# A change to a kernel

A Trainium2 kernel in raw Bass. Each change is traced through the code before it is run; then its result is given, and at the end why.

## The inputs

From the reference program:

~~~python
D_MODEL = 1024
BATCH = 1
SEQ = 128
DEPTH = 2
DEC_BATCH = 1
DEC_SEQ = 128
PAST_LEN = 128
GRID_W = 64
N_BRANCH = 4
BR_W = D_MODEL // N_BRANCH
MLA_HEADS = 4
MLA_NOPE = 64
MLA_ROPE = 32
MLA_QK = MLA_NOPE + MLA_ROPE
MLA_V = BR_W // MLA_HEADS
MLA_Q_LORA = 256
MLA_KV_LORA = 128
SC_W = BR_W
SC_K = 3
NA_HEADS = 4
NA_HD = BR_W // NA_HEADS
NA_W = NA_HEADS * NA_HD
NA_WIN_R = 8
NA_WIN_C = 16
CF_W = BR_W
CF_K = 31
D_FF = 3584
N_EXPERTS = 8
TOP_K = 2
D_FF_E = 3584
N_DENSE = (DEPTH + 1) // 2
N_MOE = DEPTH // 2
ROPE_THETA = 10000.0
EPS = 1e-6
Q_BLOCK = 128
DENSE_SWEEP_KEYS = 2048
_S1 = MLA_Q_LORA
_S2 = _S1 + MLA_KV_LORA + MLA_ROPE
_S3 = _S2 + 3 * SC_W
_S4 = _S3 + 3 * NA_W
_S5 = _S4 + 2 * CF_W
IN_COLS = _S5 + N_BRANCH * D_MODEL
IN_SPLITS = (_S1, _S2, _S3, _S4, _S5)
kernel_name = 'hybrid_diffusion_mla_natten_conv_step'
~~~

The reference program's inputs, by name, type and shape:

~~~text
x_prompt: float32 [1, 128, 1024]
x_sample: float32 [1, 128, 1024]
cache_mla_ckv: float32 [1, 2, 128, 128]
cache_mla_kpe: float32 [1, 2, 128, 32]
cache_na_k: float32 [1, 2, 128, 4, 64]
cache_na_v: float32 [1, 2, 128, 4, 64]
c: float32 [1, 1024]
c_ctx: float32 [1024]
w_ada: float32 [2, 1024, 6144]
b_ada: float32 [2, 6144]
g_norm1: float32 [2, 1024]
w_in: float32 [2, 1024, 6560]
g_qa: float32 [2, 256]
w_uq: float32 [2, 256, 384]
g_kva: float32 [2, 128]
w_ukv: float32 [2, 128, 512]
g_mla_q: float32 [2, 96]
g_mla_k: float32 [2, 96]
sc_w: float32 [2, 3, 256]
g_na_q: float32 [2, 64]
g_na_k: float32 [2, 64]
na_rpb: float32 [2, 4, 15, 31]
cf_w: float32 [2, 31, 256]
cf_b: float32 [2, 256]
cf_ln_g: float32 [2, 256]
cf_ln_b: float32 [2, 256]
w_br: float32 [2, 4, 256, 1024]
w_o: float32 [2, 1024, 1024]
g_norm2: float32 [2, 1024]
w_ff_gate: float32 [1, 1024, 3584]
w_ff_up: float32 [1, 1024, 3584]
w_ff_down: float32 [1, 3584, 1024]
w_router: float32 [1, 1024, 8]
w_e_gate: float32 [1, 8, 1024, 3584]
w_e_up: float32 [1, 8, 1024, 3584]
w_e_down: float32 [1, 8, 3584, 1024]
~~~

## The kernel

This version passes the check below. Parts that the changes do not touch are left out, as marked.

~~~python
import concourse.bass as bass
from concourse import mybir
from contextlib import ExitStack
F32 = mybir.dt.float32
F32R = mybir.dt.float32r
I32 = mybir.dt.int32
ALU = mybir.AluOpType
ACT = mybir.ActivationFunctionType
AX = mybir.AxisListType
P = 128
D = 1024
KT = D // P
TOK = 128
NT = 2 * TOK
DEPTH = 2
GRID_W = 64
# ... lines 17 to 24 left out
NEXP = 8
STRIP = 32
# ... lines 27 to 48 left out
RAW = 3
HALF = 2048
# ... lines 51 to 56 stand in the diff
K_COS, K_SIN = 640, 656
K_KEPT = 672
# ... lines 59 to 61 left out
M_TOK, M_SC, M_CF, M_GATE, M_BR, M_O, M_HALVES = 0, 5, 8, 10, 26, 30, 34
# ... lines 63 to 75 left out
STEPS = 2 * PAIRS + 1
# ... lines 77 to 104 left out
B_GATE, B_UP, B_TURN, B_Y, B_SIDE, B_LAST = 0, 1, 2, 3, 5, 7
B_LATE, B_LATE_UP = B_SIDE, B_SIDE + 1
UP_PARTS = (B_GATE, B_UP, B_LATE)
Y_PARTS = (B_Y, B_Y + 1, B_LAST)
# ... lines 109 to 118 stand in the diff
                               ("down", 2), ("gate", 5), ("down", 3), ("gate", 6)]):
    ADA_FF[2 * FFN.index((_k, _c))] = [(1, _n)]
ADA_MIX1 = [(1, 10), (1, 11)]
ADA_BANK = (7, 4, 5, 6, 7, 7, 4, 7, 4, 7, 4, 5) \
# ... lines 123 to 129 stand in the diff
def plan_slots():
    slots = []
    for l in range(DEPTH):
        h = 0
        for kind, i, n in MIXER:
# ... lines 135 to 144 left out
SLOTS = plan_slots()
SLOT_OF = []
# ... lines 147 to 149 left out
ADA_UNIT = []
MIX, FF = [[], []], []
# ... lines 152 to 161 left out
HALVES = len(SLOT_OF)
def units_before(H):
    return [ADA_UNIT.index(u) for u in ada_before(*ROLE[H])] if 0 <= H < HALVES else []
# ... lines 165 to 172 left out
def build(nc, x_prompt, x_sample, cache_mla_ckv, cache_mla_kpe, cache_na_k, cache_na_v, c, c_ctx,
# ... lines 174 to 177 left out
    with ExitStack() as ctx:
        def sb(name, shape, dt=F32):
            return ctx.enter_context(nc.sbuf_tensor(name, shape, dt))
        def sem(name):
            return ctx.enter_context(nc.semaphore(name))
        raw = sb("raw", [P, RAW, 2 * HALF])
# ... lines 184 to 188 left out
        ones = sb("ones", [P, P])
# ... lines 190 to 195 left out
        with ExitStack() as dense:
            whi = dense.enter_context(nc.sbuf_tensor("whi", [P, PIECES, PIECE], F32R))
            wlo = dense.enter_context(nc.sbuf_tensor("wlo", [P, PIECES, PIECE], F32R))
# ... lines 199 to 202 left out
            tokN = dense.enter_context(nc.sbuf_tensor("tokN", [P, 2, 768], F32))
# ... lines 204 to 222 left out
        ps = ctx.enter_context(nc.psum_tensor("ps", [P, 8, 512], F32))
# ... lines 224 to 228 left out
        sq = big[:, 0:2048].rearrange("p (k t) -> p k t", k=KT)
        hF = big[:, 2048:4096].rearrange("p (k t) -> p k t", k=KT)
        xtok = big[:, 0:2048].rearrange("p (g d) -> p g d", g=2)
# ... lines 232 to 234 left out
        cf = big[:, 7168:8192].rearrange("p (b t) -> p b t", b=4)
# ... lines 236 to 281 left out
        earlier = QTf[:, 256:320].rearrange("p (e f) -> p e f", e=NEXP)
# ... lines 283 to 290 left out
        both = qk[:, 528:528 + 2 * VIRT].rearrange("p (t e) -> p t e", t=2)
        tab = qk[:, 300:300 + 6 * (ITEMS + 1)].rearrange("p (q t i) -> p q t i", q=3, t=2)
        counts = qk[:, 400:408]
        pairs = qk[:, 410:474].rearrange("p (a e) -> p a e", a=NEXP)
        before = big[:, 2048:2048 + 64 * LEVELS * LEVELS].rearrange("p (a e) -> p a e", a=8 * LEVELS)
# ... lines 296 to 299 left out
        vals = qk[:, 740:740 + 6 * NEXP].rearrange("p (q t e) -> p q t e", q=3, t=2)
# ... lines 301 to 306 stand in the diff
         ada_used, v_turned, v_kept, x_turned, x_kept, ada_kept, ada_turned, mod_kept,
         sq_done, stat_done, ms_done, sd_done, hF_done, h_hi, h_lo, drained, xv_read,
         proj_read, pair_sum, merged_f, merged_hi, merged_lo, wo_read) = map(sem, (
             "hi_piece lo_piece piece_used consts_in x_in cond_in vrow_in small_in "
             "nacache_in cache_in router_in setup pool_pow dve_link cond_turned cond_th cond_ready bada_in "
             "ada_used v_turned v_kept x_turned x_kept ada_kept ada_turned mod_kept "
             "sq_done stat_done ms_done sd_done hF_done h_hi h_lo drained xv_read "
             "proj_read pair_sum merged_f merged_hi merged_lo wo_read").split())
        (stats_in, squared, qa_normed, na_ready, hank_in, bias_turned, bias_kept, latent_turned, latent_kept,
# ... lines 316 to 318 left out
         stored) = map(sem, (
# ... lines 320 to 324 left out
        (ff_sum, selg_done, counted, step_done, ff_act_done, ff_hid_done, ff_hi, ff_lo, ff_read, lg_done, h2_turned, h2_kept,
         mask_done, pos_done, tab_done, staged, sel_done, selT_t, selT_kept, xe_t, xe_kept,
         gate_done, up_done, part_done, up_parted, up_sum, e_hid, e_turn, e_kept, down_done, y_parted, y_first, y_kept, sc_fill,
         res_turned, res_kept, sc_gated, pair_exp, item_added, out_ready, y_stored, lg_kept, lg_turned, gap_done, xe_split) = map(sem, (
# ... lines 329 to 332 left out
        def cols(w, l, a, n):
            return w[l, :, a:a + n].rearrange("(k p) n -> p k n", p=P)
# ... lines 335 to 344 stand in the diff
                return (8, 256 if i else 512), cols(w_in, l, C_SC + 512 * i, 256 if i else 512)
            if kind == "cf":
                return (8, 512), cols(w_in, l, C_CF, 512)
            if kind == "gates":
                return (8, 512), cols(w_in, l, C_GATE + 512 * i, 512)
            if kind == "branch":
                return (8, 512), w_br[l].rearrange("n (k p) d -> p (n k) d", p=P)[:, :, 512 * i:512 * i + 512]
            if kind == "out":
                return (8, 512), cols(w_o, l, 512 * i, 512)
            if kind == "gate":
                return (8, 512), cols(w_ff_gate, 0, 512 * i, 512)
# ... lines 356 to 366 stand in the diff
            if kind == "down":
# ... lines 368 to 375 stand in the diff
        def e_load(kind, ch, i):
            j = E_LOADS.index((kind, ch))
            k = 8 if kind != "down" and ch == STEPS - 1 else 4
            return j, e_slot[e_place(j, i)].rearrange("p (k n) -> p k n", k=k)
        def split_piece(m):
# ... lines 381 to 383 left out
            buf = (2 * HALVES + m) % PIECES
            h, w = whi[:, buf, :], wlo[:, buf, :]
            if n is None:
                return j, slot[:, PIECE * r:PIECE * r + PIECE], h, w
# ... lines 388 to 394 stand in the diff
            return (1, 2, 5, 6)[m]
# ... lines 396 to 399 left out
        def _(sp):
# ... lines 401 to 417 stand in the diff
                    sp.wait_ge(lo_piece, 2 * HALVES + split_end(kind, ch))
                elif kind == "down":
                    sp.wait_ge(down_done, i * CHUNKS + (ch + 1))
                elif ch % 2 == 0 and ch < STEPS - 1:
                    sp.wait_ge(step_done, i * PAIRS + (ch // 2 + 1 - PAIRS))
                else:
                    sp.wait_ge(gate_done, i * CHUNKS + (ch + 1 - CHUNKS))
                    sp.wait_ge(up_done, i * CHUNKS + (ch + 1 - CHUNKS))
            def item_loads(e, i):
                for j, (kind, ch) in enumerate(E_LOADS):
                    if kind == "down":
                        src = w_e_down[0, bass.ds(e, 1), 512 * ch:512 * ch + 512, :]\
                            .rearrange("a (p k) n -> p (a k) n", p=P)
                    else:
                        w = w_e_gate if kind == "gate" else w_e_up
                        src = w[0, bass.ds(e, 1), :, 512 * ch:512 * ch + 512] if ch == STEPS - 1 else \
                            w[0, bass.ds(e, 1), :, 1024 * (ch // 2):1024 * (ch // 2) + 1024]
                        src = src.rearrange("a (p k) n -> p (a k) n", p=P)
                        if ch < STEPS - 1:
                            src = src[:, 4 * (ch % 2):4 * (ch % 2) + 4, :]
# ... lines 438 to 441 left out
                    elif i:
                        sp.wait_ge(piece_used, 2 * HALVES + SPLIT_PIECES)
                    elif j < RAW:
                        s = len(SLOTS) - RAW + j
                        sp.wait_ge(lo_piece, 2 * (FIRST_HALF[s] + SLOTS[s][3]))
                    elif j == RAW:
                        sp.wait_ge(piece_used, 2 * HALVES)
                    elif j == RAW + 2:
                        sp.wait_ge(stored, 64 * DEPTH)
                        sp.wait_ge(res_turned, 4)
                        sp.wait_ge(hF_done, 16)
# ... lines 453 to 455 left out
            sp.wait_ge(tab_done, 1)
# ... lines 457 to 462 left out
            for r in range(4):
                half = slice(512 * (r // 2), 512 * (r // 2) + 512)
                sp.wait_ge(out_ready, r + 1)
                sp.dma_start((y_prompt, y_sample)[r % 2][0, :, half], acc[:, r % 2, half]).then_inc(y_stored, 16)
            sp.wait_ge(y_stored, 64)
            sp.wait_ge(stored, 64 * DEPTH)
        @block.gpsimd
        def _(pool):
            pool.memset(cond32[:, :, :], 0.0).then_inc(setup, 1)
            pool.memset(ones[:, :], 1.0).then_inc(setup, 1)
            pool.memset(minus_half[:, :], -0.5).then_inc(setup, 1)
            pool.memset(scpad[:, :, :, :], 0.0).then_inc(setup, 1)
            pool.memset(cfpad[:, :, :, :], 0.0).then_inc(setup, 1)
# ... lines 476 to 486 left out
            for l in range(DEPTH):
                if l:
                    pool.wait_ge(piece_used, 2 * (MIX[l - 1][-1] + 1))
                else:
                    pool.wait_ge(ada_used, ADA_FIRST)
                for dst, src in ((wuq[:, :, :], w_uq[l].rearrange("(k p) n -> p k n", p=P)),
# ... lines 493 to 498 left out
                    pool.dma_start(dst, src).then_inc(small_in, 16)
                pool.dma_start(ckc, cache_mla_ckv[0, l]).then_inc(cache_in, 16)
                pool.dma_start(kpc, cache_mla_kpe[0, l]).then_inc(cache_in, 16)
                for rq in range(2):
                    for rk in range(2):
                        src = bass.AP(na_rpb.tensor, l * 1860 + (rk - rq + 7) * 31 + 15 - (GRID_W - 1),
# ... lines 505 to 507 left out
                if l == 0:
                    pool.wait_ge(v_turned, 2)
                    load_vectors(1)
                    pool.wait_ge(setup, 3)
# ... lines 512 to 541 left out
            pool.wait_ge(piece_used, 2 * (MIX[-1][-1] + 1))
# ... lines 543 to 545 left out
        def _(act):
            def flat2(a):
                return a.rearrange("p a b -> p (a b)")
# ... lines 549 to 556 stand in the diff
                act.activation(h, part, ACT.Copy).then_inc(hi_piece, 1)
            act.wait_ge(cond_turned, 1)
# ... lines 559 to 563 left out
            def square(p):
                act.activation(sq[:, 2 * p:2 * p + 2, :], xT[:, 2 * p:2 * p + 2, :], ACT.Square).then_inc(sq_done, 1)
# ... lines 566 to 573 stand in the diff
            def keep_vectors(m):
                dst, n = (badaT[:, m // 2, :], 48) if m % 2 else (vecT[:, m // 2, :], V_ROWS)
                act.wait_ge(v_turned, m + 1)
                act.activation(dst, ps[:, vector_bank(m), 0:n], ACT.Copy).then_inc(v_kept, 1)
            def keep_ada(a):
                act.wait_ge(ada_used, a + 1)
                if a >= 2:
                    act.wait_ge(ada_turned, a - 1)
                act.activation(ada_row(a), ps[:, ada_bank(a), :], ACT.Copy).then_inc(ada_kept, 1)
            def evac(l, f, dst, func=ACT.Copy, n=512, scale=1.0):
                act.wait_ge(piece_used, filled(l, f))
                act.activation(dst, ps[:, f % 4, 0:n], func, scale=scale).then_inc(drained, 1)
            def squares(dst, src, kept):
                act.wait_ge(drained, kept)
                act.activation(dst, src, ACT.Square).then_inc(squared, 1)
# ... lines 589 to 599 left out
            def exps(u, scale):
                act.wait_ge(max_done, u + 1)
                for s in range(3):
                    for h in range(HEADS):
                        b = HEADS * s + h
                        src = sbias[:, TOK * h:TOK * h + TOK] if u % 2 and s == 1 else \
# ... lines 606 to 613 left out
            def out_hi(u):
                act.wait_ge(o_turned, u + 1)
# ... lines 616 to 631 stand in the diff
                                       scale=vecT[:, l, V_QA + k:V_QA + k + 1]).then_inc(latent_kept, 1)
                    act.activation(ckvT, ps[:, 5, 0:384], ACT.Copy).then_inc(latent_kept, 1)
                if h == 4:
                    evac(l, 4, tokN[:, :, 512:768])
# ... lines 636 to 700 left out
            def ff_task(hh):
# ... lines 702 to 708 left out
                if kind == "up":
                    act.wait_ge(ff_hid_done, 2 * ch + q + 1)
                    if ch >= 2:
                        act.wait_ge(piece_used, ff_used("down", ch - 2))
# ... lines 713 to 719 left out
            def task(H):
                phase, l, n = ROLE[H]
                if phase == "mix":
# ... lines 723 to 742 stand in the diff
                    task(H - 1)
                    hi(H, 0)
                    norm_root(n)
                    hi(H, 1)
                else:
                    for c_ in range(2):
                        hi(H, c_)
# ... lines 750 to 756 stand in the diff
            norm_root(3)
            act.activation(small[:, 190:191], minus_half[:, :], ACT.Exp)
            def split_hi(m):
                j, part, h, _ = split_piece(m)
                act.wait_ge(e_landed[e_place(j, 0)], 16 * (j // FIRST_SLOTS + 1))
                act.wait_ge(piece_used, 2 * HALVES + m - PIECES + 1)
                act.activation(h, part, ACT.Copy).then_inc(hi_piece, 1)
            act.wait_ge(stored, 64 * DEPTH)
            for n, b in enumerate(RES_BANKS):
                t, half = res_part(n)
                dst = gate2[t] if n >= 4 else acc[:, t, :]
                act.wait_ge(res_turned, n + 1)
                act.activation(dst[:, 512 * half:512 * half + 512], ps[:, b, :], ACT.Copy).then_inc(res_kept, 1)
# ... lines 770 to 772 left out
            for n, b in enumerate((0, 2, 1, 3)):
                act.wait_ge(h2_turned, n + 1)
                half = slice(64 * (b % 2), 64 * (b % 2) + 64)
# ... lines 776 to 788 left out
            def first_expert(more):
                def silu(ch, bank, used):
                    act.wait_ge(piece_used, 2 * HALVES + used)
                    act.activation(e_gates[ch % 2][:, :], ps[:, bank, :], ACT.Silu).then_inc(up_parted, 1)
# ... lines 793 to 796 left out
                for q in range(STEPS):
# ... lines 798 to 805 left out
                    if q == 2:
                        act.wait_ge(selT_t, 1)
                        act.activation(selT[:, :], ps[:, B_LAST, 0:NT], ACT.Copy).then_inc(selT_kept, 1)
# ... lines 809 to 815 left out
            def experts(i, u, more):
                S = strips_of(i)
# ... lines 818 to 830 left out
                def lone_ready(ch):
                    at = 2 * STRIP * (ch % 2)
                    bank = lone_bank(ch)
# ... lines 834 to 911 left out
        def _(dve):
            links = [0]
            def link(ins):
                links[0] += 1
                ins.then_inc(dve_link, 1)
                dve.wait_ge(dve_link, links[0])
            tt, ts, stt = dve.tensor_tensor, dve.tensor_scalar, dve.scalar_tensor_tensor
            def lo(H, c_):
                part, h, w = piece(H, c_)
                dve.wait_ge(hi_piece, 2 * H + c_ + 1)
                tt(w, part, h.bitcast(F32), ALU.subtract).then_inc(lo_piece, 1)
            dve.wait_ge(cond_th, 1)
            dve.wait_ge(setup, 1)
# ... lines 925 to 927 left out
            def keep_modulation(a):
                l, c_ = ADA_UNIT[a]
                dve.wait_ge(ada_turned, a + 1)
                dve.wait_ge(v_kept, 2 * l + 2)
                groups = ps[:, ada_bank(a), :].rearrange("p (m j g) -> p m g j", m=4, j=4)[:, :, 0:2, :]
                m = modT[:, l, 4 * c_:4 * c_ + 4, :]
                link(dve.tensor_reduce(m, groups, AX.X, ALU.add))
                tt(m, m, badaT[:, l, 4 * c_:4 * c_ + 4].unsqueeze(2).to_broadcast([P, 4, 2]), ALU.add)\
                    .then_inc(mod_kept, 1)
            def norm_mean(n):
                dve.wait_ge(stat_done, n + 1)
                ts(rstd, ps[:, 0, 0:256], 1.0 / D, EPS, ALU.mult, ALU.add).then_inc(ms_done, 1)
            def norm_scale(n, k, count):
                l, s = divmod(n, 2)
                dve.wait_ge(mod_kept, (k // 2 + 2, 10, 16, 24)[n])
                at = (V_N2 if s else V_N1) + k
                link(stt(scaleT[:, s, k:k + count, :], modT[:, l, 24 * s + 8 + k:24 * s + 8 + k + count, :], 1.0,
                         vecT[:, l, at:at + count].unsqueeze(2).to_broadcast([P, count, 2]), ALU.add, ALU.mult))
            def norm_unit(k):
                return tt(hF[:, k:k + 2, :], xT[:, k:k + 2, :], rstd.unsqueeze(1).to_broadcast([P, 2, NT]), ALU.mult)
            def norm_modulate(n, k):
                l, s = divmod(n, 2)
                for kk in range(k, k + 2):
                    for g in range(2):
                        part = hF[:, kk, TOK * g:TOK * g + TOK]
                        ins = ts(part, part, scaleT[:, s, kk, g:g + 1], modT[:, l, 24 * s + kk, g:g + 1],
                                 ALU.mult, ALU.add)
                ins.then_inc(hF_done, 1)
            def norm_lo(n, k):
                dve.wait_ge(h_hi, 4 * n + k // 2 + 1)
                tt(hT_lo[:, k:k + 2, :], hF[:, k:k + 2, :], hT_hi[:, k:k + 2, :].bitcast(F32), ALU.subtract)\
                    .then_inc(h_lo, 1)
            def norm_root_inverse(n):
                dve.wait_ge(sd_done, n + 1)
                link(dve.reciprocal(rstd, rstd))
            def norm_apply(n, H=None):
# ... lines 964 to 967 left out
                for k in range(0, KT, 2):
                    if k + 2 < KT:
                        ins = norm_unit(k + 2)
                        if n < 3:
                            norm_lo(n, k)
                            if k == 0:
                                lo(H, 1)
                        link(ins)
# ... lines 976 to 996 stand in the diff
                dve.wait_ge(squared, 3 * l + 1)
# ... lines 998 to 1077 left out
            def softmax_max(u, scale):
# ... lines 1079 to 1087 left out
                for s in range(3):
                    src = sbias if u % 2 and s == 1 else ps[:, 5 + s, :]
# ... lines 1090 to 1113 left out
            def tap(l, pad, taps, row, k, tile):
                src = pad[:, tile, :, k:k + TOK]
# ... lines 1116 to 1129 left out
                tt(bc[:, 0:2, :], bc[:, 0:2, :], conv[:, :, :], ALU.mult).then_inc(b_ready, 1)
            def branch_d(l, first, last):
# ... lines 1132 to 1138 stand in the diff
                if h == 6:
                    na_stats(l)
                    head_norm(l, MIX[l][8])
                if h == 7:
# ... lines 1143 to 1145 left out
                    if l == 0:
                        dve.wait_ge(setup, 5)
# ... lines 1148 to 1220 left out
                if M_BR <= h < M_O:
                    for j in (2 * (h - M_BR), 2 * (h - M_BR) + 1):
                        dve.wait_ge(piece_used, 2 * MIX[l][h] + j % 2 + 1)
# ... lines 1224 to 1231 left out
                if M_O <= h:
                    dve.wait_ge(piece_used, 2 * (MIX[l][h] + 1))
# ... lines 1234 to 1240 left out
            def ff_task(hh):
# ... lines 1242 to 1255 left out
                if hh == FFN_HALVES - 1:
                    for j in range(KT):
                        if j == KT - 2:
                            dve.wait_ge(piece_used, ff_used("down", CHUNKS - 1))
# ... lines 1260 to 1268 left out
            def task(H):
                phase, l, n = ROLE[H]
                if phase == "mix":
# ... lines 1272 to 1287 stand in the diff
                    norm_mean(n)
                    lo(H, 0)
# ... lines 1290 to 1301 left out
            dve.tensor_copy(lg_row[0:NEXP, :], ps[0:NEXP, 0, 0:NT]).then_inc(lg_kept, 1)
# ... lines 1303 to 1338 left out
            def staged_select(n, src, S):
                dve.tensor_copy(stage, src).then_inc(staged, 1)
# ... lines 1341 to 1404 left out
            def add_scattered(i, done, parts=range(4), banks=SCATTER_BANKS):
                for r in parts:
                    half = slice(512 * (r // 2), 512 * (r // 2) + 512)
                    part = acc[:, r % 2, half]
# ... lines 1409 to 1415 left out
            def experts(i, u, more):
                S = strips_of(i)
# ... lines 1418 to 1491 left out
        def _(pe):
            mm = pe.matmul
# ... lines 1494 to 1499 left out
            def tok(g):
                return slice(TOK * g, TOK * g + TOK)
            def keep_busy(bank, count, at=0):
                for _ in range(count):
                    mm(ps[:, bank, at:at + 256], consts[:, K_UP:K_UP + P], consts[:, K_ID:K_ID + 256], start=True,
                       stop=True)
# ... lines 1506 to 1508 left out
            def turn_x():
                pe.wait_ge(x_in, 32)
                for b in range(4):
                    for k in (2 * b, 2 * b + 1):
                        for g in range(2):
                            a = 256 * (k % 2) + TOK * g
                            ins = turn(ps[:, b, a:a + TOK], xtok[:, g, P * k:P * k + P])
                    ins.then_inc(x_turned, 1)
# ... lines 1517 to 1523 left out
            def turn_ada(a):
                pe.wait_ge(ada_kept, a + 1)
                for q in range(4):
                    ins = turn(ps[:, ada_bank(a), P * q:P * q + P], ada_row(a)[:, P * q:P * q + P])
                ins.then_inc(ada_turned, 1)
            def ada(a):
                s = ADA_SLOT[a]
                bank = ada_bank(a)
                pe.wait_ge(raw_landed[s % RAW], 16 * (s // RAW + 1))
                if a == 4:
                    pe.wait_ge(qkv_kept, 2)
                elif a == 5:
                    pe.wait_ge(probs_kept, 6)
                elif a == 6:
                    pe.wait_ge(o_lo, 2)
                elif a in (7, 8, 9):
                    pe.wait_ge(mod_kept, a - 1)
                elif a in (10, 11):
                    pe.wait_ge(mod_kept, 10)
                elif a >= 22:
                    pe.wait_ge(ff_read, 4)
                elif a >= 12:
                    kind, ch = FFN[sorted(ADA_FF)[a - 11] // 2]
                    pe.wait_ge(ff_act_done, 2 * ch if kind == "gate" else 2 * ch + 4)
                for r in range(2):
                    for j in range(4):
                        k = 4 * r + j
                        ins = mm(ps[32 * j:32 * j + 32, bank, :], cond32[:, k, :], raw[:, s % RAW, 512 * k:512 * k + 512],
                                 start=(r == 0), stop=(r == 1))
                ins.then_inc(ada_used, 1)
            def stat(n, pairs=range(4)):
                for p in pairs:
                    pe.wait_ge(sq_done, 4 * n + p + 1)
                    for k in (2 * p, 2 * p + 1):
                        ins = mm(ps[:, 0, 0:NT], ones[:, :], sq[:, k, :], start=(k == 0), stop=(k == KT - 1))
                    if p == 3:
                        ins.then_inc(stat_done, 1)
            def normed(n, k):
                pe.wait_ge(h_lo, 4 * n + k // 2 + 1)
# ... lines 1563 to 1614 left out
            def na_q(g, h):
                return tokN[:, g, HD * h:HD * h + HD]
            def na_k(s, h):
                return tokN[:, s, 256 + HD * h:256 + HD * h + HD] if s < 2 else nakc[:, HD * h:HD * h + HD]
# ... lines 1619 to 1630 stand in the diff
                        pe.wait_ge(mod_kept, 24)
                    for k in range(2):
                        for g in range(2):
                            a = NT * k + TOK * g
# ... lines 1635 to 1648 left out
                if h == 5:
                    pe.wait_ge(qkv_kept, 5 * l + 4)
                    mm(ps[:, 4, :], ckvT[:, 256:384], wukv[:, :], start=True, stop=True).then_inc(qkv_done, 1)
# ... lines 1652 to 1688 left out
                if h == 22:
                    pe.wait_ge(ln_sq_done, l + 1)
                    for tile in range(2):
                        ins = mm(ps[:, 6, 0:NT], ones[:, :], ln_sq[:, NT * tile:NT * tile + NT],
                                 start=(tile == 0), stop=(tile == 1))
# ... lines 1694 to 1700 stand in the diff
                    free_bank(l, h)
                if h == M_BR:
# ... lines 1703 to 1706 left out
                if h == M_O:
                    pe.wait_ge(proj_read, 8 * l + 7)
# ... lines 1709 to 1721 stand in the diff
                        for g in range(2):
                            for k in range(4):
                                kk = 4 * c_ + k
                                ins = mm3(ps[:, 0, 256 * g:256 * g + 256], hT_hi[:, kk, tok(g)], hT_lo[:, kk, tok(g)],
                                          wh[:, k, :], wl[:, k, :], kk == g == 0, kk == KT - 1, shared=True)
                    elif kind == "branch":
# ... lines 1728 to 1735 left out
                    else:
                        bank = h - M_O if kind == "out" else h % 4
                        for k in range(KT):
                            if h == M_O and c_ == 0:
                                if k > 5:
                                    keep_busy(1, 1)
                                pe.wait_ge(merged_lo, 8 * l + k + 1)
# ... lines 1743 to 1755 stand in the diff
                if kind == "down":
                    pe.wait_ge(ff_lo, 2 * ch + q + 1)
                    pe.wait_ge(mod_kept, 12)
                elif ch:
# ... lines 1760 to 1764 left out
                for c_ in range(2):
                    pe.wait_ge(lo_piece, 2 * FF[hh] + c_ + 1)
                    _, wh, wl = piece(FF[hh], c_)
# ... lines 1768 to 1776 left out
                    else:
                        bank = 2 * (kind == "up") + q
                        for k in range(KT):
                            if hh == c_ == 0 and k % 2 == 0:
                                if k:
                                    keep_busy(7, 4 if k == 2 else 3)
                                normed(1, k)
                            ins = mm3(ps[:, bank, NT * c_:NT * c_ + NT], wh[:, k, :], wl[:, k, :],
                                      hT_hi[:, k, :], hT_lo[:, k, :], k == 0, k == KT - 1)
                    ins.then_inc(piece_used, 1)
                    if c_ == (hh == 0):
# ... lines 1788 to 1821 stand in the diff
                else:
                    ff(h)
            stat(3)
            for n, b in enumerate(RES_BANKS):
                t, half = res_part(n)
# ... lines 1827 to 1858 left out
            mm(ps[:, 1, 8:16], ones[:, :], mask[:, 0, :], start=False, stop=True).then_inc(pos_done, 1)
            mm(ps[:, 3, 16:24], ones[:, :], mask[:, 0, :], start=True, stop=False)
            mm(ps[:, 3, 16:24], ones[:, :], mask[:, 1, :], start=False, stop=True).then_inc(counted, 1)
# ... lines 1862 to 1886 left out
            def gate_up(S, q, i, u):
# ... lines 1888 to 1898 left out
                def cols(w, k, n):
                    return w[:, k, 512 * n:512 * n + 512]
# ... lines 1901 to 1909 left out
                if S == 3 and single:
                    for r in range(12):
# ... lines 1912 to 1916 left out
                        w, bank, k, end = (wg, B_GATE, r, 7) if r < 8 else (wu, B_UP, r - 8, 3)
# ... lines 1918 to 1921 left out
                if S == 3 and not single:
                    for r in range(12):
                        n, k = divmod(r, 4)
                        w, half, bank, done = ((wg, 0, B_GATE, gate_done), (wu, 0, B_UP, up_done),
# ... lines 1926 to 1937 left out
                if S == 2:
                    for n in range(wide):
                        bank = short_bank(ch + n)
# ... lines 1941 to 1962 left out
            def split_gate_up(q):
# ... lines 1964 to 1966 left out
                for m in range(8 * q, 8 * q + 8):
                    kind, _, r, n_ = split_part(m)
                    _, _, wh, wl = split_piece(m)
# ... lines 1970 to 2029 left out
            def experts(i, u, more):
                S = strips_of(i)
# ... lines 2032 to 2116 left out
~~~

## The check

Each version is built for the chip and then run in the instruction-level simulator with its race detector on. The run must end, and the outputs must be finite and agree with the reference within bounds. A version can fail by a data race, a semaphore race, a deadlock, NaN or inf, wrong values, a read of memory that it has not written, or a refusal by the build. The simulator fills memory that was never written with NaN and refuses most reads of bytes that still belong to an earlier tile.

## Change 1, to the kernel above

~~~diff
--- before.py
+++ after.py
@@ -51,6 +51,7 @@
 PIECE = HALF // 2
 PIECES = 4
 C_QA, C_SC, C_NA, C_CF, C_GATE = 0, 416, 1184, 1952, 2464
+TOK_W, NAQK_W = 416, 512
 V_N1, V_N2, V_QA, V_CFB, V_LNG, V_LNB, V_SC, V_CF = 0, 8, 16, 18, 20, 22, 24, 30
 V_ROWS = V_CF + 2 * CFK
 K_ID, K_UP, K_IOTA, K_MASK, K_FLIP = 0, 128, 256, 384, 512
@@ -109,10 +110,11 @@
 SCATTER_BANKS = (B_Y, B_Y + 1, B_Y, B_Y + 1)
 SCATTER_LAST = (B_TURN, B_GATE, B_Y, B_Y + 1)
 E_SELECT = 2
-MIXER = [("tok", 0, 2), ("na_qk", 0, 2), ("na_v", 0, 1), ("sc", 0, 2), ("sc", 1, 1), ("cf", 0, 2)] \
+MIXER = [("in", 0, 2), ("in", 1, 2), ("na_v", 0, 1), ("sc", 0, 2), ("sc", 1, 1), ("cf", 0, 2)] \
     + [("gates", c, 2) for c in range(8)] + [("branch", c, 2) for c in range(2)] + [("out", c, 2) for c in range(2)]
-ADA_LEAD = (0, 2, 1, 3)
-ADA_FIRST = len(ADA_LEAD)
+ADA_LEAD = (0, 2)
+ADA_SECOND = (1, 3)
+ADA_FIRST = len(ADA_LEAD) + len(ADA_SECOND)
 ADA_MIX = {6: 4, 22: 5, 24: 6, 26: 7, 28: 8, 30: 9}
 ADA_FF = {0: [(0, 10), (0, 11)]}
 for _n, (_k, _c) in enumerate([("gate", 1), ("gate", 2), ("down", 0), ("gate", 3), ("down", 1), ("gate", 4),
@@ -123,7 +125,9 @@
     + tuple(1 if FFN[n // 2][0] == "gate" else 0 for n in sorted(ADA_FF)[1:]) + (4, 5)
 def ada_before(phase, l, n):
     if phase == "mix" and l == 0:
-        return [(0, c) for c in ADA_LEAD] if n == 0 else [(0, ADA_MIX[n])] if n in ADA_MIX else []
+        if n in (0, 2):
+            return [(0, c) for c in (ADA_SECOND if n else ADA_LEAD)]
+        return [(0, ADA_MIX[n])] if n in ADA_MIX else []
     if phase == "mix":
         return ADA_MIX1 if n == 0 else []
     return ADA_FF.get(n, [])
@@ -301,6 +305,8 @@
         mask = vals[:, 1, :, :]
         stage = qk[:, 1000:1006].rearrange("p (q t) -> p q t", q=3)
         raw_landed = [sem(f"raw_landed{i}") for i in range(RAW)]
+        sq_summed = sem("sq_summed")
+        naqk_landed = [sem(f"naqk_landed{i}") for i in range(2)]
         e_landed = [sem(f"e_landed{i}") for i in range(E_SLOTS)]
         (hi_piece, lo_piece, piece_used, consts_in, x_in, cond_in, vrow_in, small_in,
          nacache_in, cache_in, router_in, setup, pool_pow, dve_link, cond_turned, cond_th, cond_ready, bada_in,
@@ -335,10 +341,6 @@
         def slot_parts(kind, l, i):
             if kind == "ada":
                 return (8, 512), cols(w_ada, l, 512 * i, 512)
-            if kind == "tok":
-                return (8, 416), cols(w_in, l, C_QA, 416)
-            if kind == "na_qk":
-                return (8, 512), cols(w_in, l, C_NA, 512)
             if kind == "na_v":
                 return (8, 256), cols(w_in, l, C_NA + 512, 256)
             if kind == "sc":
@@ -356,11 +358,18 @@
             if kind == "up":
                 return (8, 512), cols(w_ff_up, 0, 512 * i, 512)
             return (4, 1024), w_ff_down[0, 512 * i:512 * i + 512, :].rearrange("(k p) n -> p k n", p=P)
+        def in_half(s, h):
+            at, w = (4 * TOK_W, NAQK_W) if h else (0, TOK_W)
+            return raw[:, s % RAW, at:at + 4 * w].rearrange("p (k n) -> p k n", k=4)
         def piece(H, c_):
             s, h = SLOT_OF[H]
             kind, _, i, _ = SLOTS[s]
             buf = (2 * H + c_) % PIECES
-            width = {"tok": 416, "na_v": 256, "down": 1024}.get(kind, 256 if kind == "sc" and i else 512)
+            if kind == "in":
+                k, w = 2, (TOK_W, NAQK_W)[h]
+                part = in_half(s, h)[:, 2 * c_:2 * c_ + 2, :]
+                return (part,) + tuple(x[:, buf, 0:k * w].rearrange("p (k n) -> p k n", k=k) for x in (whi, wlo))
+            width = {"na_v": 256, "down": 1024}.get(kind, 256 if kind == "sc" and i else 512)
             depth = 4 if kind == "down" else 8
             whole = raw[:, s % RAW, 0:depth * width].rearrange("p (k n) -> p k n", k=depth)
             n = 2 * h + c_
@@ -368,8 +377,6 @@
                 k, w, part = 1, 1024, whole[:, n:n + 1, :]
             elif kind == "na_v":
                 k, w, part = 4, width, whole[:, 4 * n:4 * n + 4, :]
-            elif kind in ("tok", "na_qk"):
-                k, w, part = 2, width, whole[:, 2 * n:2 * n + 2, :]
             else:
                 k, w, part = 8, P, whole[:, :, P * n:P * n + P]
             return (part,) + tuple(x[:, buf, 0:k * w].rearrange("p (k n) -> p k n", k=k) for x in (whi, wlo))
@@ -388,7 +395,7 @@
             part = slot.rearrange("p (k n) -> p k n", k=4)[:, 2 * r:2 * r + 2, 512 * n:512 * n + 512]
             return (j, part) + tuple(x.rearrange("p (k n) -> p k n", k=2) for x in (h, w))
         def filled(l, f):
-            return 2 * (MIX[l][1 if f < 2 else 3 if f < 4 else f] + 1)
+            return 2 * (MIX[l][2 if f < 2 else 3 if f < 4 else f] + 1)
         def ada_row(a):
             return mid_row if a == ADA_FIRST else arow[:, a % 2, :]
         def vector_bank(m):
@@ -401,17 +408,22 @@
             sp.dma_start(consts[:, :], shape_consts[:, 0:K_KEPT]).then_inc(consts_in, 16)
             sp.dma_start(vrow[0:8, :], c_ctx.rearrange("(k p) -> k p", p=P)).then_inc(cond_in, 16)
             sp.dma_start(vrow[8:16, :], c[0].rearrange("(k p) -> k p", p=P)).then_inc(cond_in, 16)
+            sp.dma_start(xtok[:, 0, :], x_prompt[0]).then_inc(x_in, 16)
+            sp.dma_start(xtok[:, 1, :], x_sample[0]).then_inc(x_in, 16)
             for s, (kind, l, i, n) in enumerate(SLOTS):
-                (k, w), src = slot_parts(kind, l, i)
                 if s >= RAW and SLOTS[s - RAW][0] == "ada":
                     sp.wait_ge(ada_used, ADA_SLOT.index(s - RAW) + 1)
                 elif s >= RAW:
                     sp.wait_ge(lo_piece, 2 * (FIRST_HALF[s - RAW] + SLOTS[s - RAW][3]))
+                if kind == "in":
+                    sp.dma_start(in_half(s, 0), cols(w_in, l, C_QA, TOK_W)[:, 4 * i:4 * i + 4, :])\
+                        .then_inc(raw_landed[s % RAW], 16)
+                    sp.dma_start(in_half(s, 1), cols(w_in, l, C_NA, NAQK_W)[:, 4 * i:4 * i + 4, :])\
+                        .then_inc(naqk_landed[i], 16)
+                    continue
+                (k, w), src = slot_parts(kind, l, i)
                 dst = raw[:, s % RAW, 0:k * w].rearrange("p (k n) -> p k n", k=k)
                 sp.dma_start(dst, src).then_inc(raw_landed[s % RAW], 16)
-                if s == 0:
-                    sp.dma_start(xtok[:, 0, :], x_prompt[0]).then_inc(x_in, 16)
-                    sp.dma_start(xtok[:, 1, :], x_sample[0]).then_inc(x_in, 16)
             def given_back(j, i):
                 kind, ch = E_LOADS[j]
                 if isinstance(i, int) and i == 0 and kind != "down":
@@ -549,8 +561,12 @@
             def flat3(a):
                 return a.rearrange("p a b c -> p (a b c)")
             def hi(H, c_):
-                s, _ = SLOT_OF[H]
-                act.wait_ge(raw_landed[s % RAW], 16 * (s // RAW + 1))
+                s, half = SLOT_OF[H]
+                kind, l, i, _ = SLOTS[s]
+                if kind == "in" and half:
+                    act.wait_ge(naqk_landed[i], 16 * (l + 1))
+                else:
+                    act.wait_ge(raw_landed[s % RAW], 16 * (s // RAW + 1))
                 part, h, _ = piece(H, c_)
                 if 2 * H + c_ >= PIECES:
                     act.wait_ge(piece_used, 2 * H + c_ - PIECES + 1)
@@ -566,8 +582,8 @@
             def norm_root(n):
                 act.wait_ge(ms_done, n + 1)
                 act.activation(rstd, rstd, ACT.Sqrt).then_inc(sd_done, 1)
-            def norm_hi(n):
-                for p in range(4):
+            def norm_hi(n, pairs=range(4)):
+                for p in pairs:
                     act.wait_ge(hF_done, 4 * n + p + 1)
                     act.activation(hT_hi[:, 2 * p:2 * p + 2, :], hF[:, 2 * p:2 * p + 2, :], ACT.Copy)\
                         .then_inc(h_hi, 1)
@@ -616,16 +632,16 @@
                 act.activation(flat2(br_hi[:, 4 * (u % 2):4 * (u % 2) + 2, :]), ps[:, 4, :], ACT.Copy)\
                     .then_inc(o_hi, 1)
             def mixer_task(l, h):
-                if h == 1:
+                if h == 2:
                     for g in range(2):
                         evac(l, g, tokA[:, g, :], n=416)
                     squares(qk[:, 0:768].rearrange("p (g d) -> p g d", g=2), tokA[:, :, 0:384], 25 * l + 2)
+                if h == 3:
+                    for g in range(2):
+                        evac(l, 2 + g, tokN[:, g, 0:512])
                     act.wait_ge(bias_turned, l + 1)
                     act.activation(bias[:, :, :].rearrange("p h k -> p (h k)"), ps[:, 6, :], ACT.Copy)\
                         .then_inc(bias_kept, 1)
-                if h == 3:
-                    for g in range(2):
-                        evac(l, 2 + g, tokN[:, g, 0:512])
                     act.wait_ge(latent_turned, l + 1)
                     for k in range(2):
                         act.activation(qaT[:, k, :], ps[:, 4, 256 * k:256 * k + 256], ACT.Copy,
@@ -723,20 +739,22 @@
                     mixer_task(l, n)
                 else:
                     ff_task(n)
-            keep_ada(0)
             keep_x()
             act.wait_ge(x_kept, 4)
             for p in range(4):
                 square(p)
-            keep_ada(1)
+            keep_ada(0)
+            norm_root(0)
             keep_vectors(0)
             keep_vectors(1)
-            norm_root(0)
-            keep_ada(2)
-            keep_ada(3)
+            keep_ada(1)
             for H in range(HALVES):
                 n = norm_before(H)
-                if H > 1:
+                if H == 2:
+                    keep_ada(2)
+                    keep_ada(3)
+                    norm_hi(0, (2, 3))
+                elif H > 3:
                     for a in units_before(H - 1):
                         keep_ada(a)
                 if n:
@@ -750,7 +768,7 @@
                     if H:
                         task(H - 1)
                 if n is not None:
-                    norm_hi(n)
+                    norm_hi(n, range(4) if n else range(2))
                     if n == 2:
                         act.wait_ge(stored, 64)
             task(HALVES - 1)
@@ -976,21 +994,21 @@
                         norm_modulate(n, k + 2)
                     elif n < 3:
                         norm_lo(n, k)
-            def first_norm():
-                norm_root_inverse(0)
-                for k in range(0, KT, 2):
-                    ins = norm_unit(k)
-                link(ins)
-                for half in range(2):
-                    for a in (2 * half, 2 * half + 1):
-                        keep_modulation(a)
-                    norm_scale(0, 4 * half, 4)
-                    for k in (4 * half, 4 * half + 2):
-                        norm_modulate(0, k)
-                    for k in (4 * half, 4 * half + 2):
-                        if half == 0:
-                            lo(0, k // 2)
-                        norm_lo(0, k)
+            def first_norm(half):
+                if half == 0:
+                    norm_root_inverse(0)
+                    for k in range(0, KT, 2):
+                        ins = norm_unit(k)
+                    link(ins)
+                for a in (2 * half, 2 * half + 1):
+                    keep_modulation(a)
+                norm_scale(0, 4 * half, 4)
+                for k in (4 * half, 4 * half + 2):
+                    norm_modulate(0, k)
+                for k in (4 * half, 4 * half + 2):
+                    if half == 0:
+                        lo(0, k // 2)
+                    norm_lo(0, k)
             def wide_col(a, n):
                 return a.unsqueeze(2).to_broadcast([P, a.shape[1], n])
             def latents(l):
@@ -1132,7 +1150,7 @@
                 for n in range(first, last):
                     tap(l, cfpad, CFK, V_CF, n // 2, n % 2)
             def mixer_task(l, h):
-                if h == 1:
+                if h == 2:
                     latents(l)
                 if h == 5:
                     head_stats(l)
@@ -1272,16 +1290,22 @@
                     mixer_task(l, n)
                 else:
                     ff_task(n)
+            for p in range(1, 4):
+                dve.wait_ge(sq_done, p + 1)
+                link(tt(sq[:, 0:2, :], sq[:, 0:2, :], sq[:, 2 * p:2 * p + 2, :], ALU.add))
+            tt(sq[:, 0, :], sq[:, 0, :], sq[:, 1, :], ALU.add).then_inc(sq_summed, 1)
             norm_mean(0)
-            first_norm()
+            first_norm(0)
             for H in range(HALVES):
                 n = norm_before(H)
+                if H == 2:
+                    first_norm(1)
                 if H and not n:
                     if H not in (MIX[0][8], MIX[1][8]):
                         for c_ in range(2):
                             lo(H, c_)
                     task(H - 1)
-                for a in units_before(H - 1) if H > 1 else ():
+                for a in units_before(H - 1) if H > 3 else ():
                     keep_modulation(a)
                 if n:
                     task(H - 1)
@@ -1619,12 +1643,11 @@
             def na_v(s, h):
                 return tokN[:, s, 512 + HD * h:512 + HD * h + HD] if s < 2 else navc[:, HD * h:HD * h + HD]
             def attention_step(l, h):
-                if h == 1:
+                if h == 3:
                     pe.wait_ge(hank_in, 64 * (l + 1))
                     pe.wait_ge(mod_kept, ADA_FIRST)
                     mm(ps[:, 6, :], consts[:, K_FLIP:K_FLIP + P], KV[:, 2, :], start=True, stop=True)\
                         .then_inc(bias_turned, 1)
-                if h == 3:
                     pe.wait_ge(qa_normed, l + 1)
                     pe.wait_ge(cache_in, 32 * (l + 1))
                     if l:
@@ -1694,7 +1717,7 @@
                     ins.then_inc(ln_sqsum, 1)
             def mixer_half(l, h):
                 H = MIX[l][h]
-                units = units_before(H) if l or h else ()
+                units = units_before(H) if l or h > 2 else ()
                 kind, _, i, _ = SLOTS[SLOT_OF[H][0]]
                 q = SLOT_OF[H][1]
                 if kind == "na_v" or kind in ("sc", "cf", "gates"):
@@ -1709,13 +1732,12 @@
                 for c_ in range(2):
                     pe.wait_ge(lo_piece, 2 * H + c_ + 1)
                     _, wh, wl = piece(H, c_)
-                    if kind in ("tok", "na_qk"):
+                    if kind == "in":
                         for g in range(2):
-                            bank, n = (2 + g, 512) if kind == "na_qk" else (g, 416)
-                            if h < 2:
-                                normed(2 * l, 4 * q + 2 * c_)
+                            bank, n = (2 + g, NAQK_W) if q else (g, TOK_W)
+                            normed(2 * l, 4 * i + 2 * c_)
                             for k in range(2):
-                                kk = 4 * q + 2 * c_ + k
+                                kk = 4 * i + 2 * c_ + k
                                 ins = mm3(ps[:, bank, 0:n], hT_hi[:, kk, tok(g)], hT_lo[:, kk, tok(g)],
                                           wh[:, k, :], wl[:, k, :], kk == 0, kk == KT - 1)
                     elif kind == "na_v":
@@ -1743,13 +1765,13 @@
                             ins = mm3(ps[:, bank, NT * c_:NT * c_ + NT], wh[:, k, :], wl[:, k, :],
                                       hT_hi[:, k, :], hT_lo[:, k, :], k == 0, k == KT - 1)
                     ins.then_inc(piece_used, 1)
-                    if l and h == 0:
-                        keep_busy(7, 1 if c_ == 0 else 4)
+                    if l == c_ == 0 and h == 1:
+                        turn_ada(2)
+                        ada(3)
+                        turn_ada(3)
                     if c_ == (h == 0):
                         for a in units:
                             turn_ada(a)
-                    if l and h == 0 and c_:
-                        keep_busy(7, 2)
             def ff(hh):
                 kind, ch = FFN[hh // 2]
                 q = hh % 2
@@ -1788,34 +1810,38 @@
                         for a in units_before(FF[hh]):
                             turn_ada(a)
             pe.wait_ge(cond_ready, 1)
+            keep_busy(6, 4)
+            turn_x()
+            keep_busy(6, 4)
             ada(0)
-            turn_x()
+            keep_busy(6, 2)
+            pe.wait_ge(setup, 2)
+            pe.wait_ge(sq_summed, 1)
+            mm(ps[:, 0, 0:NT], ones[:, :], sq[:, 0, :], start=True, stop=True).then_inc(stat_done, 1)
             turn_ada(0)
-            ada(1)
-            pe.wait_ge(setup, 2)
-            stat(0)
-            turn_ada(1)
             pe.wait_ge(x_kept, 4)
             turn_vectors(0)
             turn_vectors(1)
-            ada(2)
-            turn_ada(2)
-            keep_busy(2, 4)
-            ada(3)
-            keep_busy(2, 1)
-            turn_ada(3)
-            keep_busy(2, 5)
+            keep_busy(6, 2)
+            ada(1)
+            keep_busy(6, 1)
+            turn_ada(1)
+            keep_busy(6, 6)
             for H in range(HALVES):
                 phase, l, h = ROLE[H]
                 n = norm_before(H)
                 if n is not None:
                     if n:
                         stat(n)
-                if H:
+                if H == 1:
+                    ada(2)
+                elif H > 3:
                     for a in units_before(H):
                         ada(a)
                 if n:
                     keep_busy(7, 6)
+                if H == 2:
+                    keep_busy(6, 3)
                 if phase == "mix":
                     mixer_half(l, h)
                     attention_step(l, h)
~~~

### Trace

1. The diff, hunk by hunk.
 - Constants: `TOK_W, NAQK_W = 416, 512`.
 - MIXER: `("in",0,2)`, `("in",1,2)` replace `tok` and `na_qk`. Ada units split into `ADA_LEAD = (0, 2)` and `ADA_SECOND = (1, 3)`; `ADA_FIRST` stays 4.
 - `ada_before`: the second pair goes before half 2.
 - New semaphores: `sq_summed`, `naqk_landed[2]`.
 - `slot_parts`, `in_half`, `piece`, `filled`: layout of the raw slot and fill counts.
 - SP: x loads come first; an "in" slot takes two DMAs.
 - ACT: `hi` waits, `norm_hi` pairs, `mixer_task` moved by one half, prologue order.
 - DVE: `first_norm(half)`, square sums, `latents` at h == 2.
 - PE: `attention_step` bias at h == 3, `mixer_half`, prologue, fillers in bank 6, `ada(2)` and `ada(3)` inside half 1, a filler at `H == 2`.

2. Slot layout. `in_half` puts tok at 0..1663 and qk at 1664..3711; the slot holds 4096 floats. A piece is 2*416 = 832 or 2*512 = 1024 floats, and PIECE is 1024. It fits. Half H=0 is in0 tok, H=1 in0 qk, H=2 in1 tok, H=3 in1 qk. `filled(0, 0)` = 2*(2+1) = 6, the count after H=2; `filled(0, 2)` = 8, after H=3. Both match the last K pieces.

3. Landing semaphores. Taking the second ada pair to be planned just before in1, the slots run ada0, ada1, in0, ada2, ada3, in1. in0 is s=2: `raw_landed[2]` reaches 16 and `naqk_landed[0]` reaches 16. in1 is s=5: `sp.wait_ge(lo_piece, 2*(0+2))` = 4, so both halves of in0 have been split before the overwrite. `naqk_landed[i]` gets one 16 per layer, and layer 1's DMA is issued long after layer 0's wait. No two increments in flight can meet one wait.

4. Sum of squares. Does DVE read squares before ACT writes them? For p=1 it waits `sq_done` 2, for p=2 3, for p=3 4, each `link`ed before the next. The last add raises `sq_summed`; PE waits 1 and multiplies `ones` (after `setup` 2) by `sq[:, 0, :]`. Bank 0 held turned x, but ACT's `act.wait_ge(x_kept, 4)` precedes every square, so its readers have finished. `stat_done` still gains one, so `stat(1)` and `norm_mean(1)` keep their counts.

5. Prologue deadlock? PE: `turn_x`, `ada(0)`, stat, `turn_ada(0)`, vectors, `ada(1)`, `turn_ada(1)`. ACT: `keep_x`, squares, `keep_ada(0)`, `norm_root(0)`, `keep_vectors` 0 and 1, `keep_ada(1)`. DVE: sums, `norm_mean(0)`, then `norm_root_inverse`, `keep_modulation(0)` needing `ada_turned` 1 and `v_kept` 2, then `keep_modulation(1)` needing `ada_turned` 2. Each wait has an earlier producer. `norm_scale(0, 0, 4)` wants `mod_kept` 2, which DVE has just raised.

6. H=0 and H=1. ACT does `hi(0,·)`, `norm_hi(0, (0,1))` on `hF_done` 1 and 2, then `hi(1,·)`. DVE does `lo(0,·)` and `norm_lo` 0 and 2, then `lo(1,·)` on `hi_piece` 3 and 4. PE half 0 uses `h_lo` 1 and 2 in banks 0 and 1. At H == 1 PE runs `ada(2)` into bank 5, since `ADA_BANK` is (7, 4, 5, 6, ...), then piece 0 of qk in banks 2 and 3, then `turn_ada(2)`, `ada(3)` into bank 6 and `turn_ada(3)`. ACT reaches `keep_ada(2)` at H == 2 with no dependence on later PE work, so `ada_kept` 3 and 4 arrive. No cycle: SP's s=4 needs only `ada_used` 2.

7. Accumulation across the interruption. Groups in banks 0 to 3 stay open from kk=0 to 7 over two halves. The ada matmuls start groups in banks 5 and 6, so their `first_mm` clears other banks. By the Trainium skill's PSUM page the zero region is only the output's own bank, so nothing is lost there.

8. Fillers in bank 6. `keep_busy(6, n)` writes `ps[:, 6, 0:256]` with start=True. In the prologue, unit 3 is not in bank 6 yet, and ACT copies it only after `ada_used` 4. Those fillers come before `ada(3)` in PE order, which closes them against unit 3.

9. The filler at H == 2. Is the reader of unit 3 finished by then? After `turn_ada(3)` bank 6 holds the turned unit, raising `ada_turned` to 4. Its reader is DVE: `keep_modulation(3)` waits `ada_turned` 4, then `tensor_reduce`s `groups = ps[:, ada_bank(a), :]`, giving columns 0, 1, 4, 5 and so on across the 512, including many below 256. That call is in `first_norm(1)`, at DVE's `if H == 2`.

10. PE's path from `turn_ada(3)` to the filler: piece c_=1 of half 1 waits `lo_piece` 4 and `normed(0, 2)`, meaning `h_lo` 2. DVE raises both before `first_norm(1)`: `norm_lo(0, 2)` in `first_norm(0)` and `lo(1, 1)` at H=1. Next is `attention_step(0, 1)`, whose printed h == 1 block has moved to h == 3. Then the H=2 pass: `norm_before` is not a norm there, `elif H > 3` is false, and `keep_busy(6, 3)` is issued. The wait that would order it, `pe.wait_ge(mod_kept, ADA_FIRST)`, is now at h == 3. `normed(0, 4)`, needing `h_lo` 3, comes only inside `mixer_half(0, 2)`, after the filler. Nothing printed orders DVE's read before PE's write.

11. Consequence. The PSUM page says a TensorE write and a VectorE read of one bank and quadrant at the same time collide, and reads may return wrong data; with nothing between them, these two can. An early filler would also replace unit 3's modulation chunk with other numbers. The missing edge is there on every schedule.

12. Remaining places. Bias in bank 6 at h == 3 keeps its `mod_kept` 4 wait. ACT's `bias_turned` wait moves with it, after evacuations 2 and 3. `latents` at h == 2 follows tokA's evacuation in the same step. These agree. Some `attention_step` lines are left out, so a hidden h == 1 wait cannot be excluded entirely, but the printed h == 1 branch is gone.

13. Forecast: layout, counts and semaphores hold. The first failure is the unordered pair on bank 6, PE's `keep_busy(6, 3)` against DVE's `keep_modulation(3)`, reported by the race detector ahead of any wrong value.

Verdict before the run: it fails with a data race (chance of passing: 6 in 100).

### Result

The version failed with a data race.

~~~text
PsumBankConflict: PSUM bank conflict (core 0): DVE READ(ps) and the earlier PE WRITE(ps) both use PSUM bank 6, partitions 0-31, and nothing orders them: the earlier instruction is PE instruction #138 and engine DVE is only synchronized with PE instructions through #123.
Prior Instruction I-5465 :  PE Matmult out=[dt.float32@ps_set+3072:[[4096, 128], [1, 256]]] in=[dt.float32@consts_set:[[672, 128], [1, 256]], dt.float32@consts_set+128:[[672, 128], [1, 128]]] start_tensor_calc=True stop_tensor_calc=True tile_size=(128, 128) tile_position=(0, 0) 
Current Instruction I-3210 : DVE TensorReduce wait:S[v_kept]>=2 out=[dt.float32@modT_set+24:[[192, 128], [1, 8]]] in=[dt.float32@ps_set+3072:[[4096, 128], [128, 4], [1, 2], [32, 4]]] op=AluOpType.add axis=AxisListType.X  update:S[dve_link]++1
~~~

## Trying a fix

Steps 9 and 10 found it: PE #138, a write at `ps_set+3072` (bank 6), is `keep_busy(6, 3)`. The DVE TensorReduce into `modT_set+24` is `keep_modulation(3)`; DVE knows PE only through #123. The filler needs a bank whose readers have finished: bank 7.

~~~diff
--- before.py
+++ after.py
@@ -1842,5 +1842,5 @@
                     keep_busy(7, 6)
                 if H == 2:
-                    keep_busy(6, 3)
+                    keep_busy(7, 3)
                 if phase == "mix":
                     mixer_half(l, h)
~~~

Bank 7 last held unit 0. DVE links `keep_modulation(0)`'s reduce before the `lo` pieces whose `lo_piece` counts PE awaits in half 1, so that read precedes the filler. The next printed user, `ada(4)`, is later on PE, and its reader waits `ada_used`. Banks 0 to 3 keep their open groups, and no count changes. The remaining risk is a hidden second fault around the moved bias and latent steps, or an unprinted user of bank 7. Chance of passing: 86 in 100.

The patched version passed the check.

The run confirms that the check finds no conflict once `keep_busy(7, 3)` is used; the patched version was not run on a chip. It cures the fault: no wait is added, and the filler, the moved bias step and the early square sum all stay. A wait for `mod_kept` 4 before the filler would also order the pair in bank 6. No other printed place calls for mending.

## Why change 1 failed

The deciding rule is in the Trainium skill's PSUM page: accesses of two engines to one bank and quadrant must be ordered, whatever columns they touch. Before the change, `pe.wait_ge(mod_kept, ADA_FIRST)` stood at h == 1, ahead of the bias matmul in bank 6, and no printed filler used that bank. A chip could be harmed, depending on timing: a collision, or unit 3 overwritten before its read.

The trace in hindsight. The first forecast was right, and the patched version passed. Steps 9 and 10 decided it by following PE from `turn_ada(3)` to the filler and finding no wait on DVE's read. Step 9 is false in "columns 0, 1, 4, 5": the message's strides 128, 1 and 32 give columns 0, 1, 32, 33, 64, 65, with 16 of the 32 read columns below 256, so the overlap stands. Step 1 is false in that ACT's whole `mixer_task` moved by one half: the tokA part did, but the bias copy moved from h == 1 to h == 3. Step 3 supposed the slot order, whose planning lines are left out. Step 12 left open a hidden wait in `attention_step`; the message settles that none orders the pair, since it says "nothing orders them". No second fault showed.

To carry over. When filler matmuls move to another PSUM bank, or a wait moves to a later half, check for each PE write, fillers included, that every ScalarE or VectorE access to the same bank and quadrant is ordered before it or after it, directly or through a chain of waits, and that the last reader of contents still needed comes before it.
